# Feature-major output projections keep their result rows on chip, in idle activation tiles of another token group, instead of reloading them from DRAM before the final normalisation

A Trainium2 kernel in Tile, reviewed for correctness before it was run.

## The reference

~~~python
import math
import jax, jax.numpy as jnp
from jax import lax
import numpy as np
D_MODEL = 1024
BATCH = 1
SEQ = 1024
DEPTH = 2
DEC_BATCH = 1
DEC_SEQ = 512
PAST_LEN = 128
GRID_W = 64
BLOCK = 128
EPS = 1e-6
ROPE_THETA = 10000.0
A_HEADS = 8
A_KV_HEADS = 2
A_HEAD_DIM = 64
A_GROUP = A_HEADS // A_KV_HEADS
A_WIDTH = A_HEADS * A_HEAD_DIM
A_KV_WIDTH = A_KV_HEADS * A_HEAD_DIM
B_HEADS = 4
B_KEY_DIM = 64
B_VAL_DIM = 128
RET_CHUNK = 128
B_QK_WIDTH = B_HEADS * B_KEY_DIM
B_V_WIDTH = B_HEADS * B_VAL_DIM
C_HEADS = 16
C_KV_HEADS = 2
C_HEAD_DIM = 64
C_GROUP = C_HEADS // C_KV_HEADS
C_WIDTH = C_HEADS * C_HEAD_DIM
C_KV_WIDTH = C_KV_HEADS * C_HEAD_DIM
WINDOW = 128
REL_BUCKETS = 32
REL_MAX_DIST = 128
AB_SPLITS = [A_WIDTH, A_KV_WIDTH, A_KV_WIDTH, A_WIDTH, B_QK_WIDTH, B_QK_WIDTH, B_V_WIDTH, B_V_WIDTH]
AB_IN = sum(AB_SPLITS)
AB_OUT = A_WIDTH + B_V_WIDTH
C_IN = 2 * C_WIDTH + 2 * C_KV_WIDTH
C_OUT = C_WIDTH
N_EVEN = (DEPTH + 1) // 2
N_ODD = DEPTH // 2
kernel_name = 'hybrid_axial_retention_window_encoder'
F32 = jnp.float32
def rmsnorm(x, g):
    xf = x.astype(F32)
    y = xf * lax.rsqrt(jnp.mean(xf * xf, axis=-1, keepdims=True) + EPS)
    if g is not None:
        y = y * g.astype(F32)
    return y.astype(x.dtype)
def rotate_pairs(x, ang):
    d = x.shape[-1]
    xf = x.astype(F32).reshape(*x.shape[:-1], d // 2, 2)
    cos = jnp.cos(ang)[:, None, :]
    sin = jnp.sin(ang)[:, None, :]
    x0, x1 = xf[..., 0], xf[..., 1]
    out = jnp.stack([x0 * cos - x1 * sin, x0 * sin + x1 * cos], axis=-1)
    return out.reshape(x.shape).astype(x.dtype)
def axial_angles(n):
    rows = n // GRID_W
    row = jnp.repeat(jnp.arange(rows, dtype=F32), GRID_W)
    col = jnp.tile(jnp.arange(GRID_W, dtype=F32), rows)
    quarter = A_HEAD_DIM // 4
    freqs = ROPE_THETA ** (-jnp.arange(quarter, dtype=F32) / quarter)
    return jnp.concatenate([row[:, None] * freqs, col[:, None] * freqs], axis=-1)
def linear_angles(n, d):
    half = d // 2
    freqs = ROPE_THETA ** (-jnp.arange(half, dtype=F32) / half)
    return jnp.arange(n, dtype=F32)[:, None] * freqs
def dense_gqa(q, k, v):
    b, n = q.shape[:2]
    nb = n // BLOCK
    qb = q.reshape(b, nb, BLOCK, *q.shape[2:]).swapaxes(0, 1)
    def attend(qblk):
        s = jnp.einsum('bqkgd,bskd->bkgqs', qblk, k).astype(F32)
        p = jax.nn.softmax(s, axis=-1).astype(v.dtype)
        return jnp.einsum('bkgqs,bskd->bqkgd', p, v)
    o = lax.map(attend, qb)
    return o.swapaxes(0, 1).reshape(b, n, -1)
def t5_bucket(rel):
    half = REL_BUCKETS // 2
    max_exact = half // 2
    ret = (rel > 0).astype(np.int32) * half
    dist = np.abs(rel)
    large = max_exact + (np.log(np.maximum(dist, 1) / max_exact) / np.log(REL_MAX_DIST / max_exact)
                         * (half - max_exact)).astype(np.int32)
    large = np.minimum(large, half - 1)
    return ret + np.where(dist < max_exact, dist, large)
def banded_sink_gqa(q, k, v, sink, rel_bias):
    b, n, kvh, grp, hd = q.shape
    nb = n // BLOCK
    pad = ((0, 0), (BLOCK, BLOCK), (0, 0), (0, 0))
    kp = jnp.pad(k, pad).reshape(b, nb + 2, BLOCK, kvh, hd)
    vp = jnp.pad(v, pad).reshape(b, nb + 2, BLOCK, kvh, hd)
    kwin = jnp.concatenate([kp[:, j:j + nb] for j in range(3)], axis=2)
    vwin = jnp.concatenate([vp[:, j:j + nb] for j in range(3)], axis=2)
    rel = np.arange(3 * BLOCK)[None, :] - BLOCK - np.arange(BLOCK)[:, None]
    in_win = jnp.asarray(np.abs(rel) <= WINDOW)
    bias = rel_bias[jnp.asarray(t5_bucket(rel))].astype(F32)
    bias = bias.transpose(2, 0, 1).reshape(kvh, grp, BLOCK, 3 * BLOCK)
    kpos = (jnp.arange(nb)[:, None] - 1) * BLOCK + jnp.arange(3 * BLOCK)[None, :]
    kvalid = (kpos >= 0) & (kpos < n)
    mask = in_win[None] & kvalid[:, None, :]
    sink_l = sink.reshape(kvh, grp)[..., None, None].astype(F32)
    qb = q.reshape(b, nb, BLOCK, kvh, grp, hd).swapaxes(0, 1)
    def attend(args):
        qblk, kblk, vblk, m = args
        s = jnp.einsum('bqkgd,bskd->bkgqs', qblk, kblk).astype(F32) + bias
        s = jnp.where(m, s, -jnp.inf)
        mx = jnp.maximum(jnp.max(s, axis=-1, keepdims=True), sink_l)
        e = jnp.exp(s - mx)
        denom = jnp.sum(e, axis=-1, keepdims=True) + jnp.exp(sink_l - mx)
        p = (e / denom).astype(vblk.dtype)
        return jnp.einsum('bkgqs,bskd->bqkgd', p, vblk)
    o = lax.map(attend, (qb, kwin.swapaxes(0, 1), vwin.swapaxes(0, 1), mask))
    return o.swapaxes(0, 1).reshape(b, n, -1)
def retention(q, k, v, log_gamma, inclusive):
    b, n, h, dk = q.shape
    dv = v.shape[-1]
    c = RET_CHUNK
    nc = n // c
    qc = q.reshape(b, nc, c, h, dk)
    kc = k.reshape(b, nc, c, h, dk)
    vc = v.reshape(b, nc, c, h, dv)
    idx = jnp.arange(c, dtype=F32)
    diff = idx[:, None] - idx[None, :]
    mask = (diff >= 0) if inclusive else (diff > 0)
    intra_decay = jnp.where(mask, jnp.exp(log_gamma[:, None, None] * jnp.where(mask, diff, 0.0)), 0.0)
    s = jnp.einsum('bnihd,bnjhd->bnhij', qc, kc) * intra_decay
    intra = jnp.einsum('bnhij,bnjhe->bnihe', s, vc)
    q_decay = jnp.exp((idx[:, None] + 1.0) * log_gamma[None, :])
    k_decay = jnp.exp((c - 1.0 - idx)[:, None] * log_gamma[None, :])
    chunk_decay = jnp.exp(c * log_gamma)
    kv = jnp.einsum('bnjhd,bnjhe->nbhde', kc * k_decay[:, :, None], vc)
    def step(state, kv_n):
        return state * chunk_decay[:, None, None] + kv_n, state
    _, states = lax.scan(step, jnp.zeros((b, h, dk, dv), F32), kv)
    cross = jnp.einsum('bnihd,nbhde->bnihe', qc * q_decay[:, :, None], states)
    return (intra + cross).reshape(b, n, h, dv)
def attn_retention_layer(x, g, w_in, qk_gain, ret_decay, w_out):
    b, n, _ = x.shape
    z = rmsnorm(x, g) @ w_in
    cuts = [int(i) for i in np.cumsum(AB_SPLITS)[:-1]]
    qa, ka, va, ga, qb, kb, vb, gb = jnp.split(z, cuts, axis=-1)
    ang = axial_angles(n)
    qa = rotate_pairs(rmsnorm(qa.reshape(b, n, A_HEADS, A_HEAD_DIM), qk_gain[0]), ang) * (A_HEAD_DIM ** -0.5)
    ka = rotate_pairs(rmsnorm(ka.reshape(b, n, A_KV_HEADS, A_HEAD_DIM), qk_gain[1]), ang)
    va = va.reshape(b, n, A_KV_HEADS, A_HEAD_DIM)
    oa = dense_gqa(qa.reshape(b, n, A_KV_HEADS, A_GROUP, A_HEAD_DIM), ka, va)
    ang_b = linear_angles(n, B_KEY_DIM)
    qb = rotate_pairs(qb.reshape(b, n, B_HEADS, B_KEY_DIM), ang_b).astype(F32)
    kb = rotate_pairs(kb.reshape(b, n, B_HEADS, B_KEY_DIM), ang_b).astype(F32) * (B_KEY_DIM ** -0.5)
    vb = vb.reshape(b, n, B_HEADS, B_VAL_DIM).astype(F32)
    log_gamma = -jnp.exp(ret_decay.astype(F32))
    fwd = retention(qb, kb, vb, log_gamma[0], True)
    bwd = jnp.flip(retention(jnp.flip(qb, 1), jnp.flip(kb, 1), jnp.flip(vb, 1), log_gamma[1], False), 1)
    ob = rmsnorm(fwd + bwd, None).reshape(b, n, B_V_WIDTH).astype(x.dtype)
    mixed = jnp.concatenate([jax.nn.silu(ga) * oa, jax.nn.silu(gb) * ob], axis=-1)
    return x + mixed @ w_out
def windowed_layer(x, g, w_in, sink, rel_bias, w_out):
    b, n, _ = x.shape
    z = rmsnorm(x, g) @ w_in
    q, k, v, gate = jnp.split(z, [C_WIDTH, C_WIDTH + C_KV_WIDTH, C_WIDTH + 2 * C_KV_WIDTH], axis=-1)
    q = q.reshape(b, n, C_KV_HEADS, C_GROUP, C_HEAD_DIM) * (C_HEAD_DIM ** -0.5)
    k = k.reshape(b, n, C_KV_HEADS, C_HEAD_DIM)
    v = v.reshape(b, n, C_KV_HEADS, C_HEAD_DIM)
    o = banded_sink_gqa(q, k, v, sink, rel_bias)
    return x + (jax.nn.silu(gate) * o) @ w_out
def trunk(x, norm_g, w_in_ab, qk_norm_a, ret_decay, w_out_ab, w_in_c, sink_c, w_out_c, rel_bias, final_norm):
    for layer in range(DEPTH):
        i = layer // 2
        if layer % 2 == 0:
            x = attn_retention_layer(x, norm_g[layer], w_in_ab[i], qk_norm_a[i], ret_decay[i], w_out_ab[i])
        else:
            x = windowed_layer(x, norm_g[layer], w_in_c[i], sink_c[i], rel_bias, w_out_c[i])
    return rmsnorm(x, final_norm)
def setup_inputs(seed: int = 0) -> dict:
    key = jax.random.key(seed)
    ks = jax.random.split(key, 12)
    nrm = jax.random.normal
    base_decay = np.log(-np.log(1.0 - 2.0 ** (-5.0 - np.arange(B_HEADS)))).astype(np.float32)
    return {
        'x_prompt': nrm(ks[0], (BATCH, SEQ, D_MODEL), F32),
        'x_sample': nrm(ks[1], (DEC_BATCH, DEC_SEQ, D_MODEL), F32),
        'norm_g': 1.0 + 0.02 * nrm(ks[2], (DEPTH, D_MODEL), F32),
        'w_in_ab': nrm(ks[3], (N_EVEN, D_MODEL, AB_IN), F32) * (D_MODEL ** -0.5),
        'qk_norm_a': 1.0 + 0.02 * nrm(ks[4], (N_EVEN, 2, A_HEAD_DIM), F32),
        'ret_decay': jnp.asarray(base_decay) + 0.05 * nrm(ks[5], (N_EVEN, 2, B_HEADS), F32),
        'w_out_ab': nrm(ks[6], (N_EVEN, AB_OUT, D_MODEL), F32) * (AB_OUT ** -0.5),
        'w_in_c': nrm(ks[7], (N_ODD, D_MODEL, C_IN), F32) * (D_MODEL ** -0.5),
        'sink_c': 0.5 * nrm(ks[8], (N_ODD, C_HEADS), F32),
        'w_out_c': nrm(ks[9], (N_ODD, C_OUT, D_MODEL), F32) * (C_OUT ** -0.5),
        'rel_bias': 0.5 * nrm(ks[10], (REL_BUCKETS, C_HEADS), F32),
        'final_norm': 1.0 + 0.02 * nrm(ks[11], (D_MODEL,), F32),
    }
def reference(x_prompt, x_sample, norm_g, w_in_ab, qk_norm_a, ret_decay, w_out_ab, w_in_c, sink_c, w_out_c, rel_bias, final_norm):
    y_prompt = trunk(x_prompt, norm_g, w_in_ab, qk_norm_a, ret_decay, w_out_ab, w_in_c, sink_c, w_out_c, rel_bias, final_norm)
    y_sample = trunk(x_sample, norm_g, w_in_ab, qk_norm_a, ret_decay, w_out_ab, w_in_c, sink_c, w_out_c, rel_bias, final_norm)
    return (y_prompt, y_sample)
_drawn_inputs = setup_inputs
def setup_inputs(seed=0):
    import zlib
    import numpy as np
    out = dict(_drawn_inputs(seed))
    spreads = {}
    factors = {'norm_g': 3.317, 'qk_norm_a': 8.0, 'sink_c': 64.0, 'final_norm': 8.002}
    for name, (base, spread) in spreads.items():
        noise = np.random.default_rng([zlib.crc32(name.encode()), seed]).standard_normal(out[name].shape)
        drawn = base * np.exp(spread * noise) if base else spread * noise
        out[name] = __import__('jax').numpy.asarray(drawn.astype(out[name].dtype))
    for name, factor in factors.items():
        out[name] = (out[name] * factor).astype(out[name].dtype)
    return out
~~~

## The kernel before

This version passed the check below.

Parts that the change does not touch are left out, as marked.

~~~python
import numpy as np
import concourse.bass as bass
import concourse.tile as tile
from concourse import mybir
from concourse.masks import make_identity
from concourse._compat import with_exitstack
F32 = mybir.dt.float32
F32R = mybir.dt.float32r
AF = mybir.ActivationFunctionType
ALU = mybir.AluOpType
AX = mybir.AxisListType
PSUM = bass.MemoryType.PSUM
DRAM = bass.MemoryType.DRAM
P = 128
D = 1024
KT = D // P
NB = 12
SEQS = ((0, 8), (8, 12))
NG = 3
GB = 4
CW = 256
ORDER = (2, 0, 1)
BLOCKS = tuple(t * GB + j for t in ORDER for j in range(GB))
PAIRS = tuple(b // 2 for b in BLOCKS[::2])
EPS = 1e-6
PRE_A = 23
POST_A = 2
LAG_B = 4
RATE_C, RATE_T = 3.40, 3.40
NEG = -1e30
@with_exitstack
def trunk_kernel(ctx, tc, x, xT, wab, woab, wc, woc, gT, qkg, ret, sink, relb, fng,
# ... lines 33 to 35 left out
    const = ctx.enter_context(tc.tile_pool(name="const", bufs=1))
    xp = ctx.enter_context(tc.tile_pool(name="xp", bufs=1))
    wp = ctx.enter_context(tc.tile_pool(name="wp", bufs=1))
    st = ctx.enter_context(tc.tile_pool(name="st", bufs=1))
    wk = ctx.enter_context(tc.tile_pool(name="wk", bufs=1))
    pp = ctx.enter_context(tc.tile_pool(name="pp", bufs=1, space=PSUM))
    dr = ctx.enter_context(tc.tile_pool(name="dr", bufs=1, space=DRAM))
    BUFS = dict(E=12, S4=3, S2=3, H=4, Q=8, T=2, O=2)
    SIZE = dict(E=512, S4=1024, S2=512, H=512, Q=512, T=512, O=512)
    def buf(tag, name, n=None, dt=F32):
        t = wk.tile([P, SIZE[tag]], dt, tag=tag, name=name, bufs=BUFS[tag])
        return t if n is None else t[:, :n]
    def ps_s(name):
        return pp.tile([P, 512], F32, tag="s", name=name, bufs=5)
    def ps_t(name):
        return pp.tile([P, 512], F32, tag="s", name=name, bufs=5)
    ring = dict(all=[0, 1, 2], fill=[0, 1, 2], out=[0, 1, 2], i=0)
    def ps_p(name, use="fill"):
        free = ring[use]
        ring["i"] = next(i % 3 for i in range(ring["i"] + 1, ring["i"] + 4) if i % 3 in free)
        return pp.tile([P, 512], F32, tag=f"pj{ring['i']}", name=name, bufs=1)
    def ps_any(name):
        return ps_p(name, "all")
    def small(name, n, bufs=2):
        return st.tile([P, n], F32, tag=name, name=name, bufs=bufs)
    order = mybir.DependencyInfo(mybir.DependencyClass.NoSync, mybir.DependencyReason.DATA)
    pace = dict(after=None, marks=[], lag=5)
    def mark(i):
        pace["marks"].append(i.ins.name)
    def paced(fn):
        m = pace["marks"]
# ... lines 67 to 69 left out
    def mm(ps, lhsT, rhs, start, stop):
        i = nc.tensor.matmul(ps, lhsT=lhsT, rhs=rhs, start=start, stop=stop)
        if pace["after"] is not None:
            tc.add_manual_dep(i.ins, pace["after"], order, reason="a filler keeps to its place in the pipeline")
# ... lines 74 to 77 left out
    def rstd_of(ss, n, width, r=None):
        ms = small("ms", 8, 3)[:, :width]
        nc.vector.tensor_scalar(ms, ss, 1.0 / n, EPS, ALU.mult, ALU.add)
        if r is None:
            r = small("rstd", 8, 4)[:, :width]
        nc.gpsimd.tensor_tensor(r, ms, nhalf[:, :width], ALU.pow)
        return r
    def scale_pool(o, i, s):
        nc.gpsimd.tensor_scalar(o, i, s, 1.0, ALU.mult, ALU.mult)
    def split(hi, lo, src, scale, pool=False):
        if scale is None:
            nc.scalar.activation(hi, src, AF.Copy)
            nc.vector.tensor_tensor(lo, src, hi.bitcast(F32), ALU.subtract)
        else:
            if pool:
                scale_pool(hi, src, scale)
            else:
                nc.scalar.activation(hi, src, AF.Copy, scale=scale)
            nc.vector.scalar_tensor_tensor(lo, src, scale, hi.bitcast(F32), ALU.mult, ALU.subtract)
    X = {}
    def new_x(k, t):
        for s in "hl":
            X[s, k, t] = xp.tile([P, 512], F32R, tag=f"x{s}{k}{t}", name=f"x{s}{k}{t}")
# ... lines 101 to 103 left out
    def load_w(arr, c, tag, lo=None, hook=None, ks=range(KT)):
        ts = {}
        for i in (k // 2 for k in ks[::2]):
            raw = wp.tile([P, 2 * CW], F32, tag="wraw", name="wraw", bufs=2)
            dma(out=raw, in_=arr[c, :, 2 * i:2 * i + 2, :].rearrange("p k n -> p (k n)"))
            w = wp.tile([P, 2, 2 * CW], F32R, tag=tag, name=tag, bufs=4)
            nc.gpsimd.tensor_scalar(w[:, 0, :], raw, 1.0, 1.0, ALU.mult, ALU.mult)
            (lo or nc.gpsimd).tensor_tensor(w[:, 1, :], raw, w[:, 0, :].bitcast(F32), ALU.subtract)
            ts[i] = w
            if hook is not None:
                hook(i)
        def get(s, k, a=0, n=CW):
            o = (k % 2) * CW + a
            return ts[k // 2][:, s, o:o + n]
        return get
    def proj_tm_k(ps, w, b, k, ks=range(KT)):
        t, o = b // GB, (b % GB) * P
        xh, xl = X["h", k, t][:, o:o + P], X["l", k, t][:, o:o + P]
        mm(ps, xh, w(0, k), k == ks[0], False)
        mm(ps, xh, w(1, k), False, False)
        mm(ps, xl, w(0, k), False, k == ks[-1])
    def proj_tm(ps, w, b, ks=range(KT)):
        for k in ks:
            proj_tm_k(ps, w, b, k, ks)
    def proj_pair(w, b, name):
        ps = ps_any(name)
        for j in range(2):
            proj_tm(ps[:, j * CW:(j + 1) * CW], w, b + j)
        return ps
    def proj_fm_k(ps, w, a, t, k, ks=range(KT)):
        mm(ps, w(0, k, a, P), X["h", k, t], k == ks[0], False)
        mm(ps, w(0, k, a, P), X["l", k, t], False, False)
        mm(ps, w(1, k, a, P), X["h", k, t], False, k == ks[-1])
    def transpose(o, i):
        return nc.tensor.transpose(o, i, ident)
# ... lines 139 to 154 left out
    def load_block(src, name, tag="E"):
        hs = []
        for i in range(2):
            h = buf(tag, f"{name}{i}")
            dma(out=h, in_=src[:, i * 512:(i + 1) * 512])
            hs.append(h)
        return hs
    def gate_pieces(w, j, k, t, gd, scale):
        ps = ps_p("psg")
        for kk in range(KT):
            proj_fm_k(ps, w, j * P, t, kk)
            if kk < KT - 1:
                yield
        with tc.high_priority():
            if scale is None:
                th = z = buf("T", "th")
                src = ps
            else:
                src = z = buf("T", "gz")
                nc.vector.tensor_tensor(z, ps, scale(t), ALU.mult)
                th = buf("T", "th")
            nc.scalar.activation(th, src, AF.Tanh, scale=0.5)
            if scale is None:
                nc.vector.scalar_tensor_tensor(z, th, 1.0, src, ALU.add, ALU.mult)
            else:
                nc.gpsimd.tensor_scalar(th, th, 1.0, 1.0, ALU.add, ALU.mult)
                nc.gpsimd.tensor_tensor(z, th, z, ALU.mult)
            dma(out=gd[k][t], in_=z)
        yield
    def gate_stream(warr, c0, gd, scale=None):
        for c in range(4):
            w = load_w(warr, c0 + c, "wg")
            for t in ORDER:
                for j in range(2):
                    yield from gate_pieces(w, j, 2 * c + j, t, gd, scale)
    class Fill:
        def __init__(self, gen, rate):
            self.gens, self.rate, self.acc = [gen], rate, 0.0
        def step(self):
            self.acc += self.rate
            while self.acc >= 1.0:
                self.acc -= 1.0
                paced(self.one)
        def one(self):
            while self.gens:
                try:
                    return next(self.gens[0])
                except StopIteration:
                    self.gens.pop(0)
        def rest(self):
            while self.gens:
                self.one()
    def stage(name):
        s = wp.tile([P, 2, 2 * CW], F32R, tag="wg", name=name, bufs=4)
        return s[:, 0, :].bitcast(F32), s[:, 1, :].bitcast(F32)
    def mix_fm(t, ks, od, gd):
        for k in ks:
            o, g = stage("mo")
            dma(out=o, in_=od[k][t])
            dma(out=g, in_=gd[k][t])
            nc.gpsimd.tensor_tensor(o, o, g, ALU.mult)
            split_x(o, k, t, 0.5)
            yield
    def out_proj_fm(t, warr, ks, res, dst, finish, prev, lo):
        acc = buf("T", "acc")
        for c in range(4):
            w = load_w(warr, c, "w", lo, None, ks)
            for a in range(2):
                k = 2 * c + a
                y, sq = stage("y")
                dma(out=y, in_=res(k))
                ps = ps_p("pso")
                for kk in ks:
                    proj_fm_k(ps, w, a * P, t, kk, ks)
                    if kk != ks[-1]:
                        yield
                for side in ahead[:1] + (prev or []):
                    next(side, None)
                nc.vector.tensor_tensor(y, ps, y, ALU.add)
                dma(out=dst[k][t], in_=y)
                nc.scalar.activation(sq if k else acc, y, AF.Square)
                if k:
                    nc.gpsimd.tensor_tensor(acc, acc, sq, ALU.add)
                yield
        dg, one = stage("dg")
        nc.gpsimd.memset(one[:, :P], 1.0)
        ps = ps_s("ssq")
        for j in range(GB):
            mm(ps[:, j:j + 1], acc[:, j * P:(j + 1) * P], one[:, 0:1], True, True)
        r = rstd_of(ps[:, :GB], D, GB)
        ps = ps_s("R")
        for j in range(GB):
            nc.vector.tensor_scalar(dg[:, j * P:(j + 1) * P], ident, r[:, j:j + 1], None, ALU.mult)
            mm(ps[:, j * P:(j + 1) * P], one[:, :P], dg[:, j * P:(j + 1) * P], True, True)
        rb = buf("T", "rb")
        nc.scalar.activation(rb, ps, AF.Copy)
        yield
        def fin():
            for k in range(KT):
                y = stage("yn")[0] if prev is None else buf("Q", "yn")
                dma(out=y, in_=dst[k][t])
                finish(t, k, y, rb)
                yield
        if prev is None:
            late.append(fin())
        else:
            yield from fin()
    late, ahead = [], []
    def drain(gens):
        while gens:
            for _ in gens.pop():
                pass
    def out_proj(t, warr, ks, res, finish):
        x1 = [load_block(res(t * GB + j), "xr") for j in range(GB)]
        for c in range(4):
            with tc.high_priority():
                w = load_w(warr, c, "wg" if c % 2 else "w", nc.vector, None, ks)
            for j in range(GB):
                ps = ps_any("pso")[:, :CW]
                proj_tm(ps, w, t * GB + j, ks)
                sl = x1[j][c // 2][:, (c % 2) * CW:(c % 2 + 1) * CW]
                with tc.high_priority():
                    nc.vector.tensor_tensor(sl, ps, sl, ALU.add)
        finish(t, x1)
    def scratch(name):
        return [[dr.tile([P, 512], F32, name=f"{name}{k}{t}")[:] for t in range(NG)] for k in range(KT)]
    o_ab, g_ab, o_c, g_c = scratch("oab"), scratch("gab"), scratch("oc"), scratch("gc")
    x1_d = {b: dr.tile([P, D], F32, name=f"x1d{b}")[:] for b in range(GB, 2 * GB)}
    x1T_d, x2T_d = scratch("x1T"), scratch("x2T")
    q_d = [[dr.tile([P, 512], F32, name=f"qd{g}_{b}")[:] for b in range(NB)] for g in range(2)]
    brow_d = dr.tile([16, 512], F32, name="browd")[:]
    btab_d = dr.tile([16, P, 512], F32, name="btabd")[:]
    sp_d = {(n, g, i): dr.tile([P, 1024 if i == 0 else 512], F32, name=f"sp{n}{g}{i}")[:]
            for n in ("ak", "av", "ch", "cl", "cv") for g in range(2) for i in range(2)}
    ident = const.tile([P, P], F32, name="ident")
    make_identity(nc, ident)
    nhalf = const.tile([P, 8], F32, name="nhalf")
    nc.vector.memset(nhalf, -0.5)
    g_sb = const.tile([P, 3 * KT], F32, name="g_sb")
    lg = const.tile([P, 8], F32, name="lg")
    kdec = const.tile([P, 8], F32, name="kdec")
    cdec = const.tile([P, 8], F32, name="cdec")
    sink_s = const.tile([P, 16], F32, name="sink_s")
    rs = const.tile([P, NB], F32, name="rs")
    nc.vector.memset(rs, 0.0)
    def load_xt(t, k):
        xt = buf("Q", "xt")
        dma(out=xt, in_=xT[k][:, t * 512:(t + 1) * 512])
        split_x(xt, k, t, g_sb[:, k:k + 1], t > 0)
    def block_stats(t):
        for b in range(t * GB, t * GB + GB):
            block_rstd(load_block(x[b], "xb", "H"), rs[:, b:b + 1])
    dma(out=g_sb, in_=gT)
    nc.scalar.activation(rs, rs, AF.Tanh)
    wkv = load_w(wab, 4, "w", None, lambda i: [load_xt(0, k) for k in ((0, 1), (2, 3, 4, 5), (6, 7), ())[i]])
    for t in range(1, NG):
        for k in range(KT):
            load_xt(t, k)
    wq0 = load_w(wab, 5, "wg")
    def rope_table(i):
        tab = buf("S4", "tab").rearrange("p (f b d) -> p f b d", f=2, b=8)
        dma(out=tab, in_=ropeA)
        qk = buf("E", "qkg_s", 128)
        dma(out=qk, in_=bcast(qkg[i:i + 1], 128))
        if i == 0:
            nc.vector.tensor_scalar(qk, qk, 0.125, None, ALU.mult)
        for f in range(2):
            nc.vector.tensor_tensor(tab[:, f], tab[:, f], qk[:, f * 64:f * 64 + 64].unsqueeze(1)
                                    .to_broadcast([P, 8, 64]), ALU.mult)
        return tab
    def rope_norm(z, tb, nh, pos, tab, outs):
        tb = tb.rearrange("p (b h d) -> p b h d", b=2, h=nh)
        nc.scalar.activation(tb, z, AF.Square)
        ss = small("ssa", 8)[:, :2 * nh]
# ... lines 329 to 352 left out
    for p in range(NB // 2):
# ... lines 354 to 357 left out
        nc.scalar.activation(z, ps, AF.Copy)
        kv_raw.append(z.rearrange("p (b s h d) -> p b s h d", b=2, s=2, h=2))
        if p % 2:
            block_stats(p // 2)
    rq, rk = rope_table(0), rope_table(1)
    ws = [load_w(wab, 0, "w")]
    def q_pieces_a(g, w, tab, filler):
        for p in PAIRS if filler else range(NB // 2):
            b = 2 * p
            ps = (ps_p if filler else ps_any)("psq")
            for j in range(2):
                for k in range(KT):
                    proj_tm_k(ps[:, j * CW:(j + 1) * CW], w, b + j, k)
                    if k % 2 and (j, k) != (1, KT - 1):
                        yield
            z, tb = stage("zq") if filler else (buf("E", "zq"), buf("H", "tbq"))
            for j in range(2):
                nc.scalar.activation(z[:, j * CW:(j + 1) * CW], ps[:, j * CW:(j + 1) * CW], AF.Copy,
                                     scale=rs[:, b + j:b + j + 1])
            qd = [buf("Q", "qdw").rearrange("p (h c d) -> p h c d", h=4, c=2) for _ in range(2)]
            rope_norm(z.rearrange("p (b h d) -> p b h d", b=2, h=4), tb, 4, b % 8, tab,
                      lambda j: [qd[j][:, :, c, :] for c in range(2)])
            for j in range(2):
                dma(out=q_d[g][b + j], in_=qd[j].rearrange("p h c d -> p (h c d)"))
            yield
    def kv_pair(p):
# ... lines 384 to 386 left out
        k = z[:, :, 0]
        rope_norm(k, buf("H", "tbk", 256), 2, (2 * p) % 8, rk, lambda j: [k[:, j]])
    def kv_group(t):
        for i in range(2):
            kk, vv = (buf("Q", n, None, F32R) for n in ("ks", "vs"))
            pt = ps_t("ptk")
            for j in range(GB):
# ... lines 394 to 397 left out
                nc.vector.tensor_tensor(vb[:, 64:128], z[:, 1, i, :], vb[:, 0:64].bitcast(F32), ALU.subtract)
            split(kk[0:64], kk[64:128], pt[0:64], None)
            for n, v in (("ak", kk), ("av", vv)):
                dma(out=group((sp_d[n, i, 0], sp_d[n, i, 1]), t), in_=v.bitcast(F32))
    dma(out=lg, in_=bcast(ret, 8))
# ... lines 403 to 434 left out
    def b_proj(w, b0):
        zs = []
        for j in range(0, GB, 2):
            ps = proj_pair(w, b0 + j, "psb")
            z = buf("E", "z")
            for i in range(2):
                nc.scalar.activation(z[:, i * CW:(i + 1) * CW], ps[:, i * CW:(i + 1) * CW], AF.Copy,
                                     scale=rs[:, b0 + j + i:b0 + j + i + 1])
            zs.append(z.rearrange("p (b d) -> p b d", b=2))
        return zs
    bmarks = []
    def retention(h, w, b0, b1):
# ... lines 447 to 453 left out
        for i0 in parts:
# ... lines 455 to 485 left out
            for j in range(GB):
                mm(kvs[i0 // GB][:, j, :], kfb[:, j, :], vs[j], True, True)
                i = mm(pss[:, j, :], kT[:, j, :], qT[:, j, :], True, True)
            bmarks.append(i.ins.name)
            sT = v4(buf("E", "sT"))
            nc.vector.scalar_tensor_tensor(sT, pss, 0.125, mrel[:, h].unsqueeze(1).to_broadcast([P, GB, P]),
                                           ALU.mult, ALU.mult)
            tiles.append((vs, qfb, sT))
        return lambda: retain(h, b0, n, parts, tiles, stt, kvs)
    def retain(h, b0, n, parts, tiles, stt, kvs):
        for i in range(n - 1):
# ... lines 497 to 520 left out
    def bias_table():
# ... lines 522 to 531 left out
        dma(out=btab_d, in_=bass.AP(brow_d.tensor, brow_d.offset, [[512, 16], [0, P], [1, 512]]))
    tail = lambda: None
    for h in range(4):
        w = ws[h]
        if h < 3:
            ws.append(load_w(wab, h + 1, "w" if h % 2 else "wg"))
        for (b0, b1) in SEQS:
            tail, last = retention(h, w, b0, b1), tail
            last()
    class Back:
# ... lines 542 to 563 left out
        def evac(self, po):
            lo = buf("O", "olo")[:64].rearrange("p (h q) -> p h q", h=4)
            nc.scalar.activation(lo, po[64:128].rearrange("p (h q) -> p h q", h=4), AF.Copy)
            oT = buf("O", "oT", 256).rearrange("p (a q) -> p a q", a=2)
            pov = po[0:64].rearrange("p (a c q) -> p a c q", a=2, c=2)
            lov = lo.rearrange("p (a c) q -> p a c q", c=2)
            for c in range(2):
                nc.vector.tensor_tensor(oT[64 * c:64 * c + 64], pov[:, :, c, :], lov[:, :, c, :], ALU.add)
            if self.gd is not None:
                return self.mix(oT)
            for a in range(2):
                dma(out=self.od[self.k0 + a][self.t][:, self.j * P:(self.j + 1) * P], in_=oT[:, a, :])
        def mix(self, oT):
# ... lines 577 to 581 left out
            for a in range(2):
# ... lines 583 to 585 left out
                split(X["h", k, self.t][:, sl], X["l", k, self.t][:, sl], oT[:, a, :], 0.5)
    def pipeline(units, prep, front, cap, frees, rate, fill, hook, before=None):
        n = len(units)
        st_ = dict(u=0, gen=None, live=0)
        ctxs, backs, pend = {0: prep(units[0])}, {}, []
        def advance():
            u = st_["u"]
            if u >= n:
                return False
            if st_["gen"] is None:
                st_["gen"] = front(units[u], ctxs.pop(u))
                if u + 1 < n:
# ... lines 598 to 609 left out
        for u in range(n):
            while u not in backs:
                advance()
                if before is not None and backs:
                    before()
                    before = None
            back = backs.pop(u)
            for kb in range(back.n):
# ... lines 618 to 620 left out
                while credit >= 1.0 and advance():
                    credit -= 1.0
                fill.step()
                for f in pend:
                    f()
                pend = [lambda bk=back, kb=kb: bk.PV(kb)]
                if kb == 0:
                    hook(units[u])
# ... lines 629 to 640 left out
    R = []
# ... lines 642 to 653 left out
    def fill_a():
        yield from q_pieces_a(1, load_w(wab, 6, "w"), rq1, True)
        rbuild()
        bias_table()
        yield from gate_stream(wab, 7, g_ab, lambda t: group(R, t))
    kv_a = {}
    def load_a(name, g, b):
        i = 0 if b < 8 else 1
        if (name, g, i) not in kv_a:
            kv_a[name, g, i] = buf(("S4", "S2")[i], name, None, F32R)
            nc.gpsimd.dma_start(out=kv_a[name, g, i], in_=sp_d[name, g, i])
        return kv_a[name, g, i]
    def front_a(u, ctx):
        g, b = u
        qh, ql = ctx
        t, j = b // GB, b % GB
        s0, s1 = (0, 8) if b < 8 else (8, 12)
        nh = (s1 - s0) // GB
        K = load_a("ak", g, b)
        nm, rl = small("nm", 4), small("rl", 4)
        l = small("l", 8).rearrange("p (h c) -> p h c", h=4)
        es = []
        for h in range(4):
            yield nh
            ss = []
            nm2 = small("nm2", 2, 4)
            for c in range(nh):
                kk = K[:, c * 512:(c + 1) * 512]
                s = ps_s("s")
                mm(s, qh[:, h * P:(h + 1) * P], kk, True, False)
                mm(s, ql[:, h * P:(h + 1) * P], kk, False, True)
                nc.vector.tensor_reduce(nm2[:, c:c + 1] if nh == 2 else nm[:, h:h + 1], s, AX.X, ALU.max, negate=True)
                ss.append(s)
                if c < nh - 1:
                    yield 0
            if nh == 2:
                nc.vector.tensor_tensor(nm[:, h:h + 1], nm2[:, 0:1], nm2[:, 1:2], ALU.min)
            eh = [buf("E", "e") for c in range(nh)]
            for c in range(nh):
                nc.scalar.activation(eh[c], ss[c], AF.Exp, bias=nm[:, h:h + 1], accum_out=l[:, h, c:c + 1])
            if nh == 2:
                nc.vector.tensor_tensor(rl[:, h:h + 1], l[:, h, 0:1], l[:, h, 1:2], ALU.add)
                nc.vector.reciprocal(rl[:, h:h + 1], rl[:, h:h + 1])
            else:
                nc.vector.reciprocal(rl[:, h:h + 1], l[:, h, 0:1])
            for c in range(nh):
                scale_pool(eh[c], eh[c], rl[:, h:h + 1])
            es.append(eh)
        return Back(lambda h, kb: es[h][kb // 4][:, (kb % 4) * P:(kb % 4 + 1) * P], s1 - s0,
                    lambda kb: load_a("av", g, b)[:, kb * P:(kb + 1) * P], o_ab, 2 * g, t, j,
                    g_ab if g == 1 and t < 2 else None)
    def fin_fm(t, k, y, rb):
        nc.gpsimd.tensor_tensor(y, y, rb, ALU.mult)
        split_x(y, k, t, g_sb[:, KT + k:KT + k + 1])
    KS_A = (0, 1, 4, 5, 6, 7, 2, 3)
    def hook_a(u):
        g, b = u
        if g == 1 and b in (BLOCKS[GB], BLOCKS[2 * GB]):
            t = 2 if b == BLOCKS[GB] else 0
            if t == 2:
                late.clear()
                fill.rest()
                fill.rate = 2.00
            drain(ahead)
            if t:
                drain([mix_fm(t, KS_A, o_ab, g_ab)])
            ahead.append(mix_fm(0 if t else 1, KS_A[:6], o_ab, g_ab))
            fill.gens.append(out_proj_fm(t, woab, KS_A, lambda k: xT[k][:, t * 512:(t + 1) * 512], x1T_d, fin_fm,
                                         None if t else late, None))
    rq1 = rope_table(0)
    ring.update(fill=[0, 1], out=[2])
    fill = Fill(fill_a(), 240 / 110.0)
    def begin():
        for _ in range(PRE_A):
            fill.one()
        tail()
        for _ in range(POST_A):
            fill.one()
    pipeline([(g, b) for g in range(2) for b in BLOCKS], prep_a, front_a, BUFS["E"],
             lambda kb, n: 4 if kb % 4 == 3 else 0, lambda n: 2.0, fill, hook_a, begin)
    drain(ahead)
    fill.rest()
    ring.update(fill=[0, 1, 2], out=[0, 1, 2])
    def fin_ab(t, x1):
        for j, hs in enumerate(x1):
            for i in range(2):
                dma(out=x1_d[t * GB + j][:, i * 512:(i + 1) * 512], in_=hs[i])
            r = block_rstd([hs[0], hs[1][:, :CW], hs[1][:, CW:]])
            for h in hs:
                scale_pool(h, h, r)
        to_x(x1, t, 1)
    out_proj(1, woab, KS_A, lambda b: x[b], fin_ab)
    wkv = load_w(wc, 0, "w")
    kd_raw = {}
    for p in PAIRS:
        ps = proj_pair(wkv, 2 * p, "pskv").rearrange("p (b c) -> p b c", b=2)
        kd = buf("E", "kd").rearrange("p (b h c d) -> p b h c d", b=2, h=2, c=2)
        vr = buf("Q", "vr", 256).rearrange("p (b h d) -> p b h d", b=2, h=2)
        for j in range(2):
            nc.scalar.activation(kd[:, j], ps[:, j, 0:128].rearrange("p (h d) -> p h d", h=2).unsqueeze(2)
                                 .to_broadcast([P, 2, 2, 64]), AF.Copy)
        nc.scalar.activation(vr.rearrange("p b h d -> p b (h d)"), ps[:, :, 128:256], AF.Copy)
        kd_raw[p] = kd, vr
    for i in (1, 0):
        KH, KL, V = seq_tiles(F32R, "KH", "KL", "V")
        for t in ORDER:
            pt = ps_t("ptk")
            for j in range(GB):
                b = t * GB + j
                kd, vr = kd_raw[b // 2]
                transpose(pt[:, j * P:(j + 1) * P], kd[:, b % 2, i].rearrange("p c d -> p (c d)"))
                vb = at(V, b)
                nc.scalar.activation(vb[:, 0:64], vr[:, b % 2, i, :], AF.Copy)
                nc.vector.tensor_tensor(vb[:, 64:128], vr[:, b % 2, i, :], vb[:, 0:64].bitcast(F32), ALU.subtract)
            split(group(KH, t), group(KL, t), pt, None)
        if i == 1:
            spill(KH, "ch")
            spill(KL, "cl")
            spill(V, "cv")
    def q_pieces(w, j, t, qst):
        ps = ps_p("psq")
        for k in range(KT):
            proj_fm_k(ps, w, j * P, t, k)
            if k < KT - 1:
                yield
        for e in range(2):
            r0, r1 = 64 * e, 64 - 64 * e
# ... lines 781 to 786 left out
    class FillC:
        def __init__(self):
            self.gates, self.cur, self.acc, self.more = gate_stream(wc, 5, g_c), iter(()), 0.0, []
        def fill_set(self, n):
            if n < 4 * NG:
# ... lines 792 to 795 left out
            for j in range(2):
                if n < 4 * NG:
                    yield from q_pieces(self.w, j, t, qs[n])
                if n > 0:
                    for _ in range(9):
                        if next(self.gates, self) is not self:
                            yield
        def start(self, n):
# ... lines 804 to 812 left out
        def one(self):
            if next(self.cur, self) is self:
                while self.more and next(self.more[0], self) is self:
                    self.more.pop(0)
        def rest(self):
            for _ in self.cur:
                pass
            while self.more:
                self.one()
    fillc = FillC()
    fillc.start(0)
    def prep_c(u):
        pass
    def load_bias(c):
        if c not in bias_c:
            bias_c[c] = [buf("E", "bias", 384) for h in range(4)]
            for h in range(4):
                dma(out=bias_c[c][h], in_=bass.AP(btab_d.tensor, btab_d.offset + (4 * c + h) * P * 512 + 127,
                                                  [[511, P], [1, 384]]))
    def load_c(c, names, out):
        if c // 2 not in out:
            out[c // 2] = seq_tiles(F32R, *names)
            for i in range(2):
# ... lines 836 to 839 left out
        return at(load_c(c, ("cv",), v_c)[0], kb)
    def front_c(u, ctx):
        c, b = u
        t, j = b // GB, b % GB
        if j == 0:
            fillc.start(c * NG + ORDER.index(t) + 1)
        load_bias(c)
        KH, KL = load_c(c, ("ch", "cl"), k_c)
        bias = bias_c[c]
        s0, s1 = (0, 8) if b < 8 else (8, 12)
        k0, k1 = max(b - 1, s0), min(b + 2, s1)
        nk = (k1 - k0) * P
        bo = (k0 - b + 1) * P
        mx, nm, l, se, rl = (small(n, 8 if n == "l" else 4) for n in ("mx", "nm", "l", "se", "rl"))
        yield 4
        es = [buf("E", "ec", 384) for h in range(4)]
        i = 0 if b < 8 else 1
        rr = slice((k0 - 8 * i) * P, (k1 - 8 * i) * P)
        for h in range(4):
            s = ps_s("sc")[:, :nk]
            q = qs[c * NG + ORDER.index(t)][h][:, j * P:(j + 1) * P]
            mm(s, q, KH[i][:, rr], True, False)
            mm(s, q, KL[i][:, rr], False, True)
            nc.vector.tensor_tensor_reduce(es[h][:, :nk], s, bias[h][:, bo:bo + nk], 1.0,
                                           sink_s[:, 4 * c + h:4 * c + h + 1], ALU.add, ALU.max, mx[:, h:h + 1])
            if h % 2:
                p = slice(h - 1, h + 1)
                nc.vector.tensor_scalar(nm[:, p], mx[:, p], -1.0, None, ALU.mult)
                for a in (h - 1, h):
                    nc.scalar.activation(es[a][:, :nk], es[a][:, :nk], AF.Exp, bias=nm[:, a:a + 1],
                                         accum_out=l[:, a:a + 1])
                nc.vector.tensor_tensor(se[:, p], sink_s[:, 4 * c + h - 1:4 * c + h + 1], nm[:, p], ALU.add)
                nc.scalar.activation(se[:, p], se[:, p], AF.Exp)
                nc.vector.tensor_tensor(l[:, p], l[:, p], se[:, p], ALU.add)
                nc.vector.reciprocal(rl[:, p], l[:, p])
                for a in (h - 1, h):
                    scale_pool(es[a][:, :nk], es[a][:, :nk], rl[:, a:a + 1])
            if h < 3:
                yield 0
        return Back(lambda h, kb: es[h][:, kb * P:(kb + 1) * P], k1 - k0, lambda kb: vget_c(c, k0 + kb), o_c, 2 * c, t, j,
                    g_c if (c, t) == (3, 1) else None)
    def fin_out(t, k, y, rb):
        nc.vector.scalar_tensor_tensor(y, y, g_sb[:, 2 * KT + k:2 * KT + k + 1], rb, ALU.mult, ALU.mult)
        dma(out=(out_p0, None, out_s)[t][k], in_=y)
    KS_C = tuple(range(KT))
    def hook_c(u):
        c, b = u
        if c == 3 and b in (BLOCKS[GB], BLOCKS[2 * GB]):
            t = 2 if b == BLOCKS[GB] else 0
            for _ in fillc.gates:
                pass
            if t == 2:
                late.clear()
            drain(ahead)
            drain([mix_fm(t, KS_C if t else KS_C[6:], o_c, g_c)])
            ahead.append(mix_fm(0 if t else 1, KS_C[:6], o_c, g_c))
            fillc.more.append(out_proj_fm(t, woc, KS_C, lambda k: x1T_d[k][t], x2T_d, fin_out, None if t else late, nc.vector))
    pipeline([(c, b) for c in range(4) for b in BLOCKS], prep_c, front_c, BUFS["E"] - 4,
             lambda kb, n: 4 if kb == n - 1 else 0, lambda n: 3.5, fillc, hook_c)
    drain(ahead)
    fillc.rest()
    fn = buf("S4", "fn")
    dma(out=fn, in_=bcast(fng, D))
    def fin_c(t, x2):
        for j, hs in enumerate(x2):
            r = block_rstd([hs[0], hs[1][:, :CW], hs[1][:, CW:]])
            nc.gpsimd.tensor_tensor(hs[0], hs[0], fn[:, :512], ALU.mult)
            nc.vector.scalar_tensor_tensor(hs[1], hs[1], r, fn[:, 512:], ALU.mult, ALU.mult)
            nc.scalar.activation(hs[0], hs[0], AF.Copy, scale=r)
            for i, h in enumerate(hs):
                dma(out=out_p1[j][:, i * 512:(i + 1) * 512], in_=h)
    out_proj(1, woc, KS_C, lambda b: x1_d[b], fin_c)
def _constants():
    perm = np.concatenate([np.arange(0, 64, 2), np.arange(1, 64, 2)])
    f16 = (10000.0 ** (-np.arange(16) / 16)).astype(np.float32)
    f32 = (10000.0 ** (-np.arange(32) / 32)).astype(np.float32)
    pos = np.arange(1024)
    angA = np.concatenate([(pos // 64).astype(np.float32)[:, None] * f16,
                           (pos % 64).astype(np.float32)[:, None] * f16], axis=1)
    angB = pos.astype(np.float32)[:, None] * f32
    def table(a):
        a = a.astype(np.float64)
        c, s = np.cos(a), np.sin(a)
        t = np.stack([np.concatenate([c, c], 1), np.concatenate([-s, s], 1)]).astype(np.float32)
        return np.ascontiguousarray(t.reshape(2, 8, P, 64).transpose(2, 0, 1, 3))
    i = np.arange(P)
    dist = np.stack([np.maximum(i[None, :] - i[:, None], 0), np.maximum(i[:, None] - i[None, :], 0)], 1)
    kdist = np.stack([127 - i] * 4 + [i] * 4, 1)
    qdist = np.broadcast_to(np.stack([i + 1, P - i]), (P, 2, P))
    rel = np.arange(512) - 255
    ret = (rel > 0).astype(np.int32) * 16
    d = np.abs(rel)
    large = 8 + (np.log(np.maximum(d, 1) / 8) / np.log(128 / 8) * 8).astype(np.int32)
    bucket = ret + np.where(d < 8, d, np.minimum(large, 15))
    onehot = (bucket[None, :] == np.arange(32)[:, None])
    wmask = np.broadcast_to(np.where(d <= 128, 0.0, NEG), (16, 512))
    f = lambda a: np.ascontiguousarray(a.astype(np.float32))
    return perm, dict(ropeA=table(angA), ropeB=table(angB), dist=f(dist), kdist=f(kdist), qdist=f(qdist),
                      onehot=f(onehot), wmask=f(wmask))
def _chunks(w, cols):
    w = w[:, cols] if cols is not None else w
    n = w.shape[1] // CW
    return np.ascontiguousarray(w.reshape(KT, P, n, CW).transpose(2, 1, 0, 3))
def kernel(x_prompt, x_sample, norm_g, w_in_ab, qk_norm_a, ret_decay, w_out_ab, w_in_c, sink_c, w_out_c,
           rel_bias, final_norm):
    import concourse.bacc as bacc
    from concourse.bass_utils import run_bass_kernel_spmd
    A = np.asarray
# ... lines 948 to 954 left out
    for h in range(8):
        cols.append(qa + 64 * h + perm)
    cols += [ga + r(512), gb + r(512)]
    cols = np.concatenate(cols)
# ... lines 959 to 962 left out
    inputs = dict(
# ... lines 964 to 967 left out
        wc=_chunks(A(w_in_c)[0], colc),
        woc=_chunks(A(w_out_c)[0], None),
        gT=np.ascontiguousarray(np.concatenate([A(norm_g), A(final_norm).reshape(1, D)]).reshape(3, KT, P)
                                .transpose(2, 0, 1).reshape(P, 3 * KT)),
# ... lines 972 to 980 left out
    for name in ["x", "xT", "wab", "woab", "wc", "woc", "gT", "qkg", "ret", "sink", "relb", "fng",
# ... lines 982 to 984 left out
        args.append(nc.dram_tensor(f"in_{name}", a.shape, mybir.dt.from_np(a.dtype), kind="ExternalInput").ap())
    for n, shape in (("out_p0", (KT, P, 512)), ("out_p1", (GB, P, D)), ("out_s", (KT, P, 512))):
        args.append(nc.dram_tensor(n, shape, F32, kind="ExternalOutput").ap())
    with tile.TileContext(nc, schedule_with_timeline_sim=True) as tc:
        trunk_kernel(tc, *args)
    res = run_bass_kernel_spmd(nc, [arrays], core_ids=[0])
    y = res.results[0]
    p0, s_ = (y[n].reshape(D, 512).T for n in ("out_p0", "out_s"))
    return np.concatenate([p0, y["out_p1"].reshape(512, D)])[None], np.ascontiguousarray(s_)[None]
~~~

## The change

`out_proj_fm` used to write each residual-added row tile to DRAM scratch and load it back once the row norm was known. The change holds the eight rows in SBUF, in the h/l activation slots of a token group whose projections are finished (`spare_y`, four k indices times two halves). The layer-1 scratch `x2T_d` and its round trip go away. The earlier group's finishing steps now run two per output row, each pair just ahead of the mix step that takes its slots back, and each projection is handed its own list of side work.

~~~diff
--- before.py
+++ after.py
@@ -214,25 +214,34 @@
             dma(out=g, in_=gd[k][t])
             nc.gpsimd.tensor_tensor(o, o, g, ALU.mult)
             split_x(o, k, t, 0.5)
             yield
-    def out_proj_fm(t, warr, ks, res, dst, finish, prev, lo):
+    def spare_y(u, k, name):
+        kk, s = home[k // 2], "hl"[k % 2]
+        return xp.tile([P, 512], F32R, tag=f"x{s}{kk}{u}", name=name).bitcast(F32)
+    home = []
+    def out_proj_fm(t, warr, ks, res, dst, finish, prev, lo, sides, u=None):
         acc = buf("T", "acc")
+        ys = []
         for c in range(4):
             w = load_w(warr, c, "w", lo, None, ks)
             for a in range(2):
                 k = 2 * c + a
                 y, sq = stage("y")
+                if u is not None:
+                    y = spare_y(u, k, "yk")
+                ys.append(y)
                 dma(out=y, in_=res(k))
                 ps = ps_p("pso")
                 for kk in ks:
                     proj_fm_k(ps, w, a * P, t, kk, ks)
                     if kk != ks[-1]:
                         yield
-                for side in ahead[:1] + (prev or []):
+                for side in 2 * (prev or []) + sides:
                     next(side, None)
                 nc.vector.tensor_tensor(y, ps, y, ALU.add)
-                dma(out=dst[k][t], in_=y)
+                if dst is not None:
+                    dma(out=dst[k][t], in_=y)
                 nc.scalar.activation(sq if k else acc, y, AF.Square)
                 if k:
                     nc.gpsimd.tensor_tensor(acc, acc, sq, ALU.add)
                 yield
@@ -250,10 +259,13 @@
         nc.scalar.activation(rb, ps, AF.Copy)
         yield
         def fin():
             for k in range(KT):
-                y = stage("yn")[0] if prev is None else buf("Q", "yn")
-                dma(out=y, in_=dst[k][t])
+                if u is not None:
+                    y = ys[k]
+                else:
+                    y = buf("Q", "yn")
+                    dma(out=y, in_=dst[k][t])
                 finish(t, k, y, rb)
                 yield
         if prev is None:
             late.append(fin())
@@ -279,9 +291,9 @@
     def scratch(name):
         return [[dr.tile([P, 512], F32, name=f"{name}{k}{t}")[:] for t in range(NG)] for k in range(KT)]
     o_ab, g_ab, o_c, g_c = scratch("oab"), scratch("gab"), scratch("oc"), scratch("gc")
     x1_d = {b: dr.tile([P, D], F32, name=f"x1d{b}")[:] for b in range(GB, 2 * GB)}
-    x1T_d, x2T_d = scratch("x1T"), scratch("x2T")
+    x1T_d = scratch("x1T")
     q_d = [[dr.tile([P, 512], F32, name=f"qd{g}_{b}")[:] for b in range(NB)] for g in range(2)]
     brow_d = dr.tile([16, 512], F32, name="browd")[:]
     btab_d = dr.tile([16, P, 512], F32, name="btabd")[:]
     sp_d = {(n, g, i): dr.tile([P, 1024 if i == 0 else 512], F32, name=f"sp{n}{g}{i}")[:]
@@ -705,8 +717,9 @@
     def fin_fm(t, k, y, rb):
         nc.gpsimd.tensor_tensor(y, y, rb, ALU.mult)
         split_x(y, k, t, g_sb[:, KT + k:KT + k + 1])
     KS_A = (0, 1, 4, 5, 6, 7, 2, 3)
+    home[:] = KS_A[:4]
     def hook_a(u):
         g, b = u
         if g == 1 and b in (BLOCKS[GB], BLOCKS[2 * GB]):
             t = 2 if b == BLOCKS[GB] else 0
@@ -718,9 +731,9 @@
             if t:
                 drain([mix_fm(t, KS_A, o_ab, g_ab)])
             ahead.append(mix_fm(0 if t else 1, KS_A[:6], o_ab, g_ab))
             fill.gens.append(out_proj_fm(t, woab, KS_A, lambda k: xT[k][:, t * 512:(t + 1) * 512], x1T_d, fin_fm,
-                                         None if t else late, None))
+                                         None if t else late, None, ahead[:], 1 if t else None))
     rq1 = rope_table(0)
     ring.update(fill=[0, 1], out=[2])
     fill = Fill(fill_a(), 240 / 110.0)
     def begin():
@@ -730,10 +743,11 @@
         for _ in range(POST_A):
             fill.one()
     pipeline([(g, b) for g in range(2) for b in BLOCKS], prep_a, front_a, BUFS["E"],
              lambda kb, n: 4 if kb % 4 == 3 else 0, lambda n: 2.0, fill, hook_a, begin)
+    fill.rest()
+    drain(late)
     drain(ahead)
-    fill.rest()
     ring.update(fill=[0, 1, 2], out=[0, 1, 2])
     def fin_ab(t, x1):
         for j, hs in enumerate(x1):
             for i in range(2):
@@ -881,8 +895,9 @@
     def fin_out(t, k, y, rb):
         nc.vector.scalar_tensor_tensor(y, y, g_sb[:, 2 * KT + k:2 * KT + k + 1], rb, ALU.mult, ALU.mult)
         dma(out=(out_p0, None, out_s)[t][k], in_=y)
     KS_C = tuple(range(KT))
+    home[:] = KS_C[:4]
     def hook_c(u):
         c, b = u
         if c == 3 and b in (BLOCKS[GB], BLOCKS[2 * GB]):
             t = 2 if b == BLOCKS[GB] else 0
@@ -892,13 +907,15 @@
                 late.clear()
             drain(ahead)
             drain([mix_fm(t, KS_C if t else KS_C[6:], o_c, g_c)])
             ahead.append(mix_fm(0 if t else 1, KS_C[:6], o_c, g_c))
-            fillc.more.append(out_proj_fm(t, woc, KS_C, lambda k: x1T_d[k][t], x2T_d, fin_out, None if t else late, nc.vector))
+            fillc.more.append(out_proj_fm(t, woc, KS_C, lambda k: x1T_d[k][t], None, fin_out, None if t else late,
+                                          nc.vector, ahead[:], 1 if t else 2))
     pipeline([(c, b) for c in range(4) for b in BLOCKS], prep_c, front_c, BUFS["E"] - 4,
              lambda kb, n: 4 if kb == n - 1 else 0, lambda n: 3.5, fillc, hook_c)
+    fillc.rest()
+    drain(late)
     drain(ahead)
-    fillc.rest()
     fn = buf("S4", "fn")
     dma(out=fn, in_=bcast(fng, D))
     def fin_c(t, x2):
         for j, hs in enumerate(x2):
~~~

## The check

The check is the build for the chip, then a run in the instruction-level simulator with its race detector on. The run must end, and the outputs must be finite and agree with the reference within bounds. The ways it can end:

A. it passes
B. a data race: two accesses to the same memory (SBUF, PSUM or DRAM) that nothing orders, a PSUM bank conflict among them
C. a semaphore race: a wait that different increments can meet, or an increment or clear that is not ordered with a wait and can change what the wait sees
D. deadlock or hang: instructions wait on each other for ever, whether the build finds the cycle, the simulator stops, or the run times out
E. NaN or inf turns up in an output or on the way
F. wrong values: finite, but they differ from the reference by more than the check allows
G. a read of memory that was never written or still holds another tile's data, or an access out of bounds
H. the build refuses the kernel: no space, an operand or instruction that the hardware rules do not allow, or a check of the builder such as low-precision accumulation
I. the chip stops the program with an error

## The review, before the run

**Highest risk: slot order on the one-buffer `x{s}{k}{t}` tags.** `spare_y` puts a new tile on a tag that `new_x` also uses. Every access to the old tile should therefore be emitted before the new tile's first write, or the build may find a slot deadlock. A stale `X[...]` read could also lead to such a deadlock.

*Layer 0, t=2, u=1.*
- `home` is (0,1,4,5), so y0..y7 occupy 0h,0l,1h,1l,4h,4l,5h,5l of group 1.
- The previous tiles are read by the kv, q, retention and gate projections. The hook calls `fill.rest()` before appending the projection, so all those reads are already emitted.
- `Back.mix` for t=1 writes k = 2,3, outside `home`.

*Taking them back.*
- `mix_fm(1, KS_A[:6])` calls for k = 0,1,4,5,6,7 in turn. Its step i needs y[2i] and y[2i+1] finished.
- `for side in 2 * (prev or []) + sides` emits fin(2i), fin(2i+1), then mix step i. After row 0 two fins precede mix k=0, and after row 3 eight fins precede mix k=5. The match is exact.
- `late` is filled before `out_proj_fm(0)` starts, because `Fill.one` pops the finished generator first.

*Could mix(1) run early?* The old `ahead[:1]` was read live, so a late `out_proj_fm(2)` could have advanced `mix_fm(1)`. Now `ahead[:]` is copied at creation, and t=2 holds only `mix_fm(0)`. After the pipeline the order is `fill.rest()`, `drain(late)`, `drain(ahead)`, so the mix cannot overtake the fins there either.

*Layer 1, t=2, u=1.*
- q set 11 still reads `X[.,.,1]` during the t=0 units.
- `FillC.one` touches `more` only when `next(self.cur, self) is self`. `start(11)` runs in the front of unit (3,0), before the hook. Gates are drained in the hook.
- `home` is (0..3) and `Back.mix` uses k = 6,7, so they do not overlap.

*Layer 1, t=0, u=2.* Once filled, `X[.,0..3,2]` is read only by the matmuls of `out_proj_fm(2)`, which is complete by then. `fin_out` does not call `new_x`. Layer 0 correctly passes `None` here, since `fin_fm` refills `X[.,.,2]`.

**T tag, two buffers.** The order is acc(2), rb(2), acc(0), rb(0). rb(2) keeps its slot until the last fin of t=2. Sixteen `next` calls are made over eight rows and eight are needed, so it is released by row 3.

**wg tag, four buffers.** With `u` set, the stage tile holds only `sq`, so pressure falls. At k=0 that tile is never written. The passing kernel already has such a tile: `nm2` when `nh == 1`. Mix tiles may be first written between its creation and its first write, which is harmless because the slot is taken at the first write.

**In-place reuse of y.** Layer 0 stores y to `x1T_d`, squares it, then `fin_fm` multiplies it in place on GpSimd. The Trainium skill's "DMA: Bandwidth & Descriptors" says only the completion semaphore orders a DMA against later work. All these accesses go through one tile, so a wait is generated for the store.

**DRAM.** `x1T_d` is still written for both groups and read as the layer-1 residual. `dst` is `None` only in layer 1, where both calls give `u`, so `dst[k][t]` in `fin` is unreachable there. `x2T_d` has no remaining use in the shown code.

**Types and shapes.** The tile is [128, 512] F32R viewed as F32, the same size as its tag. `stage` already writes F32 through such a view and `split` bitcasts whole tiles. No matmul reads a spare tile, and `new_x` makes a fresh F32R tile afterwards.

**PSUM, semaphores and numerics.** Banks and matmul flags are untouched, no manual semaphore exists, and values are bit-identical to the DRAM round trip.

**Least trusted place:** the fin/mix interleave, which relies on `home` being the prefix of the mix order. It holds for both `KS_A` and `KS_C`.

Chances: A 90%, B 1%, C 0.5%, D 4%, E 0.5%, F 1.5%, G 1.5%, H 1%, I 0%.

Forecast: A.

## The result

The version passed the check. It also gave the right result on a Trainium2 chip.

## An earlier try

An earlier version of this change deadlocked:

~~~text
DeadlockException: Deadlock detected!
Tile xh01_16794 (needed by I-16796, InstActivation from kernel.py::95) is waiting for a slot of tag 'xh01' (without tag= or offset=, a tile's tag is its name) of pool 'xp' (bufs=1); all of that tag's slots are held by yk_16200.
Tile xh11_16911 (needed by I-16913, InstActivation from kernel.py::95) is waiting for a slot of tag 'xh11' (without tag= or offset=, a tile's tag is its name) of pool 'xp' (bufs=1); all of that tag's slots are held by yk_16449.
Tile xh21_17005 (needed by I-17007, InstActivation from kernel.py::95) is waiting for a slot of tag 'xh21' (without tag= or offset=, a tile's tag is its name) of pool 'xp' (bufs=1); all of that tag's slots are held by yk_16647.
Tile y_17024 (needed by I-17096, InstActivation from kernel.py::244) is waiting for a slot of tag 'wg' of pool 'wp' (bufs=4); all of that tag's slots are held by mo_16790, mo_16907, mo_17001, mo_17087.
Tile xh31_17091 (needed by I-17093, InstActivation from kernel.py::95) is waiting for a slot of tag 'xh31' (without tag= or offset=, a tile's tag is its name) of pool 'xp' (bufs=1); all of that tag's slots are held by yk_16939.
[cut]
~~~

From that version to this one:

~~~diff
--- before.py
+++ after.py
@@ -213,36 +213,36 @@
             dma(out=o, in_=od[k][t])
             dma(out=g, in_=gd[k][t])
             nc.gpsimd.tensor_tensor(o, o, g, ALU.mult)
             split_x(o, k, t, 0.5)
             yield
     def spare_y(u, k, name):
         kk, s = home[k // 2], "hl"[k % 2]
         return xp.tile([P, 512], F32R, tag=f"x{s}{kk}{u}", name=name).bitcast(F32)
     home = []
-    def out_proj_fm(t, warr, ks, res, dst, finish, prev, lo, u=None):
+    def out_proj_fm(t, warr, ks, res, dst, finish, prev, lo, sides, u=None):
         acc = buf("T", "acc")
         ys = []
         for c in range(4):
             w = load_w(warr, c, "w", lo, None, ks)
             for a in range(2):
                 k = 2 * c + a
                 y, sq = stage("y")
                 if u is not None:
                     y = spare_y(u, k, "yk")
                 ys.append(y)
                 dma(out=y, in_=res(k))
                 ps = ps_p("pso")
                 for kk in ks:
                     proj_fm_k(ps, w, a * P, t, kk, ks)
                     if kk != ks[-1]:
                         yield
-                for side in 2 * (prev or []) + ahead[:1]:
+                for side in 2 * (prev or []) + sides:
                     next(side, None)
                 nc.vector.tensor_tensor(y, ps, y, ALU.add)
                 if dst is not None:
                     dma(out=dst[k][t], in_=y)
                 nc.scalar.activation(sq if k else acc, y, AF.Square)
                 if k:
                     nc.gpsimd.tensor_tensor(acc, acc, sq, ALU.add)
                 yield
         dg, one = stage("dg")
@@ -726,32 +726,33 @@
             if t == 2:
                 late.clear()
                 fill.rest()
                 fill.rate = 2.00
             drain(ahead)
             if t:
                 drain([mix_fm(t, KS_A, o_ab, g_ab)])
             ahead.append(mix_fm(0 if t else 1, KS_A[:6], o_ab, g_ab))
             fill.gens.append(out_proj_fm(t, woab, KS_A, lambda k: xT[k][:, t * 512:(t + 1) * 512], x1T_d, fin_fm,
-                                         None if t else late, None, 1 if t else None))
+                                         None if t else late, None, ahead[:], 1 if t else None))
     rq1 = rope_table(0)
     ring.update(fill=[0, 1], out=[2])
     fill = Fill(fill_a(), 240 / 110.0)
     def begin():
         for _ in range(PRE_A):
             fill.one()
         tail()
         for _ in range(POST_A):
             fill.one()
     pipeline([(g, b) for g in range(2) for b in BLOCKS], prep_a, front_a, BUFS["E"],
              lambda kb, n: 4 if kb % 4 == 3 else 0, lambda n: 2.0, fill, hook_a, begin)
+    fill.rest()
+    drain(late)
     drain(ahead)
-    fill.rest()
     ring.update(fill=[0, 1, 2], out=[0, 1, 2])
     def fin_ab(t, x1):
         for j, hs in enumerate(x1):
             for i in range(2):
                 dma(out=x1_d[t * GB + j][:, i * 512:(i + 1) * 512], in_=hs[i])
             r = block_rstd([hs[0], hs[1][:, :CW], hs[1][:, CW:]])
             for h in hs:
                 scale_pool(h, h, r)
         to_x(x1, t, 1)
@@ -902,23 +903,24 @@
             t = 2 if b == BLOCKS[GB] else 0
             for _ in fillc.gates:
                 pass
             if t == 2:
                 late.clear()
             drain(ahead)
             drain([mix_fm(t, KS_C if t else KS_C[6:], o_c, g_c)])
             ahead.append(mix_fm(0 if t else 1, KS_C[:6], o_c, g_c))
             fillc.more.append(out_proj_fm(t, woc, KS_C, lambda k: x1T_d[k][t], None, fin_out, None if t else late,
-                                          nc.vector, 1 if t else 2))
+                                          nc.vector, ahead[:], 1 if t else 2))
     pipeline([(c, b) for c in range(4) for b in BLOCKS], prep_c, front_c, BUFS["E"] - 4,
              lambda kb, n: 4 if kb == n - 1 else 0, lambda n: 3.5, fillc, hook_c)
+    fillc.rest()
+    drain(late)
     drain(ahead)
-    fillc.rest()
     fn = buf("S4", "fn")
     dma(out=fn, in_=bcast(fng, D))
     def fin_c(t, x2):
         for j, hs in enumerate(x2):
             r = block_rstd([hs[0], hs[1][:, :CW], hs[1][:, CW:]])
             nc.gpsimd.tensor_tensor(hs[0], hs[0], fn[:, :512], ALU.mult)
             nc.vector.scalar_tensor_tensor(hs[1], hs[1], r, fn[:, 512:], ALU.mult, ALU.mult)
             nc.scalar.activation(hs[0], hs[0], AF.Copy, scale=r)
             for i, h in enumerate(hs):
~~~

## Why

**What the earlier try shows.** The held tags are `xh01`, `xh11`, `xh21` and `xh31`. `spare_y` builds a tag from `home[k // 2], "hl"[k % 2]` and `u`. These tags are group 1 with home (0, 1, 2, 3), so the failure is in layer 1 with `KS_C`, in the `t=2` call. By that formula the holders `yk_16200`, `yk_16449`, `yk_16647` and `yk_16939` are rows 0, 2, 4 and 6.

The waiters are new activation tiles, first written in `split` by `nc.scalar.activation(hi, src, AF.Copy, scale=scale)`, which is line 95 by count. Only `mix_fm(1, ...)` refills these four tags there.

In code order, `yk_16200` comes first and `xh01_16794` later. The last uses of `yk_16200` are in `fin()`, which is later still, because `late.append(fin())` stands at the end of the call. The later tile therefore waits for the earlier one, whose release depends on instructions after the waiter.

The rest of the cycle runs through `wg`:
- `y_17024` is the stage tile of row 7: it follows row 6's `yk_16939`, and one mix step, `mo_17001`, lies between them.
- It needs a slot for its first write, the Square of that row.
- The four `wg` slots are held by `mo` tiles, which cannot be released until their `split_x` gets a slot.
- `rb` needs `acc`, and `acc` needs that Square.

The mix steps are numbered between `yk_16647` and `I-17096`, the Square of row 7, so they were emitted inside the call. The cause is the live read `ahead[:1]`. The second hook drained `mix_fm(0)` and appended `mix_fm(1)` while the `t=2` call still had rows left. The kernel before passed with the same live read, because no result row then lived in an activation slot.

**Why this version holds.**
- *Side work.* `ahead[:]` is copied when the call is created, so `t=2` steps only `mix_fm(0)`. Once the hook has drained that generator, `next(side, None)` does nothing.
- *Return of the slots.* In the `t=0` call, `2 * (prev or []) + sides` emits fins 2i and 2i+1, then mix step i. Both rows of `home[i]` are finished before `new_x` takes their tags, since `home` is the first four of each mix order. One fin per row, or the mix placed first, would break this (not run).
- *Tail.* `fill.rest()` and `fillc.rest()` now precede `drain(late)` and `drain(ahead)`. The old order could emit the remaining mix steps before the fins. It was changed together with the copy, so no run isolates it.
- *First borrowing.* In layer 0, `fill.rest()` runs before the `t=2` call is appended. In layer 1, `FillC.one` reaches `more` only when `cur` is exhausted, and the gates are drained in the hook. The `u=2` rows are first written after the `t=2` call has ended.
- *Values.* The rows that `fin()` reads are the same fp32 data that the DRAM copy held.

**Not settled.** The printout is cut, so it does not say whether layer 0 was stuck too. Nor does it show whether the wrong emission order alone, without a full `wg`, would have stopped the build.

## On a chip

This version also gave the right result on a Trainium2 chip, so little is left open for that run. In layer 0 a row's store to `x1T_d` is followed by an in-place multiply of the same tile. The Trainium skill's page "DMA: Bandwidth & Descriptors" says that only the full completion count shows a DMA has finished, and no run shown varies that timing.

## The review in hindsight

The forecast was right. The deciding step was the question "Could mix(1) run early?". The review saw that the old `ahead[:1]` "was read live, so a late `out_proj_fm(2)` could have advanced `mix_fm(1)`", and found it closed by the copy `ahead[:]` and the new tail order. The earlier try deadlocked in just that way.

One reason was too weak. On the `wg` tag the review wrote that mix tiles first written between the stage tile's creation and its first write are "harmless because the slot is taken at the first write". In the earlier try that very position was a leg of the cycle: `mo_17087` is numbered between `y_17024` and its first write, `I-17096`, and all four slots were held by mix tiles. It is harmless here because each mix step can finish. `mix_fm(0)` writes tags that no spare row holds, and `mix_fm(1)` follows the fins that free its tags.

Naming the fin/mix interleave as the least trusted place was sound. The try failed nearby, over which call steps the mix.

## What to carry to other kernels

When a result is kept on chip in slots borrowed from another tile, list every piece of code that takes those slots back, and check that each is emitted after the borrower's last read. Where generators are interleaved, look for lists read live: here a hook swapped the side work under a call that was still running, which was harmless until the rows lived in the borrowed slots. In a deadlock message, follow the other full tags as well, since the cycle may close through a staging pool with few slots.
